# A change to a kernel

A Trainium2 kernel in raw Bass. Each change is traced through the code before it is run; then its result is given, and at the end why.

## The inputs

From the reference program:

~~~python
D_MODEL = 2048
BATCH = 1
SEQ = 256
DEPTH = 1
CHUNK = 64
Q_BLOCK = 128
SB_HEADS = 8
SB_HEAD_DIM = 128
D_SB = SB_HEADS * SB_HEAD_DIM
D_CONV = D_MODEL // 2
CONV_WIDTH = 31
D_FF = 4 * D_MODEL
EPS = 1e-6
IN_SPLITS = (D_SB, D_SB, D_SB, D_CONV, D_CONV, D_MODEL, D_MODEL)
D_IN = sum(IN_SPLITS)
MEM_LEN = 256
RMS_EPS = 1e-6
DN_HEAD_DIM = 128
DN_WIDTH = D_MODEL // 2
DN_HEADS = DN_WIDTH // DN_HEAD_DIM
DN_CONV = 4
DN_CHUNK = 64
RW_HEAD_DIM = 64
RW_WIDTH = D_MODEL - DN_WIDTH
RW_HEADS = RW_WIDTH // RW_HEAD_DIM
RW_DECAY_LORA = 64
RW_AAA_LORA = 64
RW_GATE_LORA = 128
RW_GN_EPS = 64e-5
DN_COLS = 4 * DN_WIDTH + 2 * DN_HEADS
RW_COLS = 3 * RW_WIDTH + RW_DECAY_LORA + RW_AAA_LORA + RW_GATE_LORA
IN_COLS = DN_COLS + RW_COLS
XA_HEADS = 4
XA_HEAD_DIM = 128
XA_WIDTH = XA_HEADS * XA_HEAD_DIM
FFN_HIDDEN = 4 * D_MODEL
_drawn_inputs = setup_inputs
def setup_inputs(seed=0):
    out = dict(first_inputs(seed))
    for name, value in second_inputs(seed + 1).items():
        if name != "x":
            out[name + "_2"] = value
    return out
def setup_inputs(seed=0):
    import zlib
    import numpy as np
    out = dict(_drawn_inputs(seed))
    spreads = {}
    factors = {'g_conv_ln': 3.865,
     'b_conv_ln': 4.654,
     'g_post_mix': 3.362,
     'g_pre_mlp': 3.772,
     'g_post_mlp': 4.06,
     'mix_norm_w_2': 4.854,
     'dn_norm_w_2': 64.0,
     'rw_w2_2': 64.0,
     'rw_a0_2': 5.393,
     'rw_a2_2': 5.964,
     'rw_k_k_2': 64.0,
     'rw_k_a_2': 8.0,
     'rw_ln_w_2': 175.908,
     'rw_ln_b_2': 200.0,
     'xa_norm_w_2': 42.911,
     'mem_norm_w_2': 43.053,
     'ffn_norm_w_2': 35.328,
     'final_norm_w_2': 21.082}
    for name, (base, spread) in spreads.items():
        noise = np.random.default_rng([zlib.crc32(name.encode()), seed]).standard_normal(out[name].shape)
        drawn = base * np.exp(spread * noise) if base else spread * noise
        out[name] = jnp.asarray(drawn.astype(out[name].dtype))
    for name, factor in factors.items():
        out[name] = (out[name] * factor).astype(out[name].dtype)
    return out
~~~

## The kernel

This version passes the check below. Parts that the changes do not touch are left out, as marked.

~~~python
from contextlib import ExitStack
import numpy as np
import concourse.bass as bass
from concourse import mybir
F32 = mybir.dt.float32
F32R = mybir.dt.float32r
ALU = mybir.AluOpType
ACT = mybir.ActivationFunctionType
AX = mybir.AxisListType
P = 128
T = 256
D = 2048
DT = D // P
EPS = 1e-6
PAD = 4
COLS = T + PAD
# ... lines 17 to 39 left out
LEVELS = 7
HALF = P // 2
# ... lines 42 to 47 left out
    before = (i[:, None] < i[None, :]).astype(np.float32)
# ... lines 49 to 51 left out
    return np.concatenate([np.eye(P, dtype=np.float32), np.ones((P, P), np.float32), later, before, big, incl, head],
                          axis=1)
# ... lines 54 to 60 left out
    out.append(np.concatenate([np.eye(HALF, dtype=np.float32)] * 2, axis=0))
    return np.stack(out, axis=1)
# ... lines 63 to 65 left out
        self.k0, self.x_from, self.bias, self.tiles, self.norm = k0, x_from, bias, tiles, norm
        self.tokens = kind in ("tokens", "tokens add")
        self.last = self.tokens and k0 == (FF_PIECES - 1) * D
# ... lines 69 to 71 left out
        self.b0, self.s0, self.sum0, self.sq0 = plan.blocks, plan.slabs, plan.sums, plan.squares
# ... lines 73 to 88 left out
class Steps:
    def __init__(self, sem, names):
        self.sem, self.names, self.n = sem, names, 0
    def at(self, name, r=0):
        return r * len(self.names) + self.names.index(name) + 1
    def done(self, ins, name, r=0):
        self.n += 1
        assert self.at(name, r) == self.n, (name, r, self.names[(self.n - 1) % len(self.names)])
        ins.then_inc(self.sem, 1)
    def wait(self, eng, name, r=0):
        eng.wait_ge(self.sem, self.at(name, r))
# ... lines 100 to 103 left out
def build_program(nc, a, out):
    plan = Plan()
    ctx = ExitStack()
    with ctx:
# ... lines 108 to 115 left out
        def sem(name):
            return ctx.enter_context(nc.semaphore(name))
# ... lines 118 to 130 left out
        work = at("work", [P, 64, COLS], F32)
# ... lines 132 to 141 left out
        def v1(name, i=0):
# ... lines 143 to 181 left out
        att_z, att_zs, att_ln, att_sp, att_s, att_t = [sem("att_" + n) for n in ("z", "zs", "ln", "sp", "s", "t")]
# ... lines 183 to 185 left out
        ln_sum, ln_mid, ln_sq, ln_var, ln_std = [sem("ln_" + n) for n in ("sum", "mid", "sq", "var", "std")]
# ... lines 187 to 195 left out
        def dve_link(ins):
            seq["dve"] += 1
            ins.then_inc(dve_seq, 1)
            nc.vector.wait_ge(dve_seq, seq["dve"])
# ... lines 200 to 203 left out
        def run_blocks(eng, n, unroll, body, after=None, each=None):
# ... lines 205 to 260 left out
        def take_half(act, g, i, v):
# ... lines 262 to 269 left out
            else:
                for t in range(2):
                    c = g.bias + 2 * (i * g.unroll + v) + t
                    ins = nc.scalar.activation(half[:, t], pg[:, par, t, T:2 * T], ACT.Identity,
                                               bias=vec[:, bass.ds(c, 1)])
                ins.then_inc(half_out, 1)
        def gemm_act(act, g, after=None, follows=None, each=None, left=0, after_first=False):
# ... lines 277 to 364 left out
        def gemm_dve(dve, g, after=None, follows=None, each=None, left=0, ahead=None):
# ... lines 366 to 377 left out
        def tokens_slab(pe, g, par, j, slot, s):
            first, last = j == 0, j == g.groups - 1
# ... lines 380 to 395 left out
        def gemm_pe(pe, g, after=None, x_tiles=None, of=None, each=None, begun=0):
# ... lines 397 to 451 left out
        def first_act(act, j):
            act.wait_ge(resid_in[j], 16)
            for k in range(4 * j, 4 * j + 4):
                nc.scalar.activation(xb[:, k, 0:T], resid[:, k], ACT.Copy, scale=v1("g_pre_mix", k)).then_inc(first_hi, 1)
# ... lines 456 to 475 left out
        def norm_root(act, n):
# ... lines 477 to 481 left out
            nc.scalar.activation(rs[:, :], rs[:, :], ACT.Exp, scale=-0.5).then_inc(norm_rs, 1)
# ... lines 483 to 500 left out
        def mem_act(act, k):
# ... lines 502 to 504 left out
            nc.scalar.activation(xb[:, k, 0:T], work[:, MEM + k, PAD:COLS], ACT.Copy,
                                 scale=v2("mem_norm_w_2", k)).then_inc(mem_hi, 1)
# ... lines 507 to 511 left out
        def mem_root_act(act):
# ... lines 513 to 515 left out
            nc.scalar.activation(rs_mem, rs_mem, ACT.Exp, scale=-0.5).then_inc(mem_rs, 1)
# ... lines 517 to 558 left out
        def token_std_act(act, g, n):
# ... lines 560 to 564 left out
            nc.scalar.activation(token_std, token_tot, ACT.Sqrt, scale=1.0 / D, bias=EPS).then_inc(token_sd, 1)
# ... lines 566 to 623 left out
        def gained_act(act, n, m, gain, k):
            nc.scalar.activation(xa[:, k, 0:T], resid[:, k], ACT.Copy, scale=gain(k)).then_inc(norm_hi, 1)
# ... lines 626 to 689 left out
        def y_weight_act(act, k, weight):
            y = work[:, YS + k, PAD:COLS]
            nc.scalar.activation(y, y, ACT.Copy, scale=weight(k)).then_inc(y_weighted, 1)
# ... lines 693 to 711 left out
        def y_scale_dve(dve, e, q, n):
            norm_rs_dve(dve, n)
            dve.wait_ge(y_weighted, DT * e + 4 * q + 4)
            root = rs
            nc.vector.tensor_tensor(y4(q), y4(q), root[:, None, :].to_broadcast([P, 4, T]), ALU.mult).then_inc(y_ready, 1)
# ... lines 717 to 727 left out
        def next_act(act, e, n, q, weight):
            if not e:
                wait_added(act, e, q)
            for k in range(4 * q, 4 * q + 4):
                if e:
                    act.wait_ge(acc_tile, k + 1)
                nc.scalar.activation(xa[:, k, 0:T], resid[:, k], ACT.Copy, scale=weight(k)).then_inc(norm_hi, 1)
# ... lines 735 to 810 left out
        def att_act(act, m):
# ... lines 812 to 817 left out
            if m % 2 == 0:
# ... lines 819 to 825 left out
                act_link(nc.scalar.activation(la[:, :], la[:, :], ACT.Exp, scale=-1.0))
                nc.scalar.activation(la[:, :], la[:, :], ACT.Ln, bias=1.0).then_inc(att_ln, 1)
            else:
                act.wait_ge(att_t, h + 1)
                nc.scalar.activation(la[:, :], zs[:, :], ACT.Exp).then_inc(att_a, 1)
        def att_dve(dve, m):
# ... lines 832 to 838 left out
            if m % 2 == 0:
# ... lines 840 to 844 left out
                dve_link(nc.vector.scalar_tensor_tensor(out=la[:, :], in0=zs[:, :], scalar=0.0, in1=la[:, :],
                                                        op0=ALU.max, op1=ALU.add))
                nc.vector.tensor_tensor(diag(la), diag(la), both("before"), ALU.mult).then_inc(att_sp, 1)
            else:
                dve.wait_ge(att_s, h + 1)
                dve_link(nc.vector.tensor_tensor(zs[:, :], zs[:, :], ps[1][:, 0:3 * P], ALU.subtract))
# ... lines 851 to 869 left out
        def ln_act(act, m):
# ... lines 871 to 873 left out
            if m == 2:
                act.wait_ge(ln_var, 1)
                act_link(nc.scalar.activation(rs[:, :], ps[1][:, 0:T], ACT.Ln, scale=1.0 / CV, bias=EPS))
                nc.scalar.activation(rs[:, :], rs[:, :], ACT.Exp, scale=-0.5).then_inc(ln_std, 1)
            if m in (3, 4):
                act.wait_ge(ln_y, 1)
                for c in range(4 * (m - 3), 4 * (m - 2)):
                    ins = nc.scalar.activation(work[:, 16 + c, PAD:COLS], work[:, TY + c, PAD:COLS], ACT.Sigmoid,
                                               scale=v1("g_conv_ln", c), bias=v1("b_conv_ln", c))
# ... lines 883 to 890 left out
        def ln_dve(dve, m):
# ... lines 892 to 895 left out
            if m == 3:
                dve.wait_ge(ln_y, 1)
                for c in range(8):
                    ins = nc.vector.tensor_scalar(work[:, TK + c, PAD:COLS], work[:, TY + c, PAD:COLS],
                                                  v1("g_conv_ln", c), v1("b_conv_ln", c), ALU.mult, ALU.add)
# ... lines 901 to 910 left out
        def pair(x, m, a0=0, a1=T):
            return x[:, 2 * m:2 * m + 2, a0:a1]
        def gate_act(act, t0, m, done):
            nc.scalar.activation(pair(gates(t0), m), pair(gates(t0), m), ACT.Sigmoid).then_inc(done, 1)
        def merge_act(act, m):
            if m >= 0:
                act.wait_ge(merged, m + 1)
                nc.scalar.activation(pair(xa, m), pair(gates(TGS), m), ACT.Copy).then_inc(merged_hi, 1)
        def merge_dve(dve, m):
            if m >= 1:
                dve.wait_ge(merged_hi, m)
                nc.vector.tensor_tensor(pair(xa, m - 1, T, 2 * T), pair(gates(TGS), m - 1),
                                        pair(xa, m - 1).bitcast(F32), ALU.subtract).then_inc(x_ready, 2)
            if m < 8:
                dve.wait_ge(evacuated, g_cvo.b0 + m + 3)
                nc.vector.tensor_tensor(pair(gates(TGS), m), pair(gates(TGS), m), pair(gates(TGC), m),
# ... lines 927 to 935 left out
        DQ, DK, DV, DZ, RR, RK, RV, RL, RG, GA, GB = 0, 8, 16, 24, 32, 40, 48, 56, 57, 58, 59
        g_dn = Gemm(plan, "dn", w2in, D, 0, 1024, xa, "normed", (work, DQ, PAD), norm=4)
        g_gab = Gemm(plan, "gab", w2in, D, 4096, BW, xa, "normed", (work, GA, PAD), tiles=1, norm=4)
        g_vz = Gemm(plan, "dn vz", w2in, D, 1024, 3072, xa, "normed", (work, DK, PAD), norm=4)
# ... lines 940 to 954 left out
        masks = over("masks", [P, LEVELS, HALF], "work", 60 * COLS * 4)
        dnc = over("dnc", [P, 24, T], "xb", 0)
        slot = lambda name, n: over(name, [P, 8, P], "xb", 4096 * n)
        dn_at_, dn_n, dn_e, dn_v = (slot(f"dn_{x}", n) for n, x in ((0, "attn"), (1, "n"), (6, "e"), (7, "v")))
        dn_xx = over("dn_xx", [P, 2, 2, 4, HALF], "xb", 4096 * 2)
        dn_xt = slot("dn_xt", 3)
        dn_nm, dn_tt = (over(f"dn_{x}", [P, 8, HALF], "xb", 4096 * n) for n, x in ((4, "nm"), (5, "tt")))
        dn_eq = over("dn_eq", [P, 4, P], "xb", 4096 * 2)
# ... lines 963 to 996 left out
        rw_xx = [over(f"rw_xx{c}", [P, 2, 2, 4, HALF], "xa", byte) for c, byte in enumerate((8192, 12288, 28672))]
# ... lines 998 to 1004 left out
        rw_g2 = over("rw_g2", [P, 1024], "xa", 20480)
        xs = over("xs", [P, 8, T], "work", 16 * COLS * 4)
# ... lines 1007 to 1015 stand in the diff
        half4 = lambda n: ps[n][:, 0:T].rearrange("p (b c) -> p b c", b=4)
        upper4 = lambda n: ps[2 * n][:, T:2 * T].rearrange("p (b c) -> p b c", b=4)
        update = lambda n: p4[:, 2 * n:2 * n + 2, T:T + P].rearrange("p x (b c) -> p x b c", b=4)
# ... lines 1019 to 1027 left out
        swapped = ((LOW, HIGH), (HIGH, LOW))
        def inverse_pe(pe, S, r, upper, nm, xx, tt):
            last = LEVELS - 1
# ... lines 1031 to 1037 stand in the diff
                        if l == last:
                            ins = nc.tensor.matmul(half4(2 * n)[LOW, m], lhsT=upper[:, 4 * n + m], rhs=xx[LOW, n, 0, m],
                                                   start=True, stop=True)
                            continue
                        for h, o in swapped:
                            if l:
                                ins = nc.tensor.matmul(half4(2 * n)[o, m], lhsT=nm[l % len(nm)][h, 4 * n + m], rhs=xx[h, n, 0, m],
                                                       start=True, stop=True)
                            else:
                                ins = nc.tensor.matmul(half4(2 * n)[h, m], lhsT=nm[0][h, 4 * n + m], rhs=const("ident")[h, h],
                                                       start=True, stop=True)
                    S.pe.done(ins, f"t{l}{s_}", r)
# ... lines 1050 to 1052 left out
                for s_, (n, four) in FOUR.items():
                    S.act.wait(pe, f"t{l}{s_}", r)
                    for m in range(4):
                        if l == last:
                            ins = nc.tensor.matmul(upper4(n)[LOW, m], lhsT=tt[LOW, 4 * n + m], rhs=xx[LOW, n, 1, m],
# ... lines 1058 to 1065 left out
                    S.pe.done(ins, f"u{l}{s_}", r)
                yield
        def inverse_act(act, S, r, xx, tt, xt):
            yield
            for l in range(1, LEVELS):
                h = slice(0, P) if l + 1 < LEVELS else LOW
                for s_, (n, four) in FOUR.items():
                    S.pe.wait(act, f"t{l}{s_}", r)
                    if l > 1:
                        S.pe.wait(act, f"u{l - 1}{s_}", r)
                    S.act.done(nc.scalar.activation(tt[h, four], half4(2 * n)[h], ACT.Copy), f"t{l}{s_}", r)
                if l + 1 == LEVELS:
                    S.dve.wait(act, f"u{l - 1}b", r)
                    for h, o in swapped:
                        ins = nc.scalar.activation(xt[h, :, h].rearrange("p (n m) c -> p n m c", n=2), xx[o, :, 1], ACT.Copy)
                    S.act.done(ins, "xt", r)
                yield
                yield
        mask = lambda l: masks[:, l, None, :].to_broadcast([P, 4, HALF])
        eye = masks[:, LEVELS - 1, None, :].to_broadcast([P, 4, HALF])
        def inverse_m0_dve(S, r, n_, nm):
            for s_, (n, four) in FOUR.items():
                S.dve.done(nc.vector.tensor_tensor(nm[0][:, four], n_[:, four, LOW], mask(0), ALU.mult), f"m0{s_}", r)
        def inverse_x0_dve(dve, S, r, nm, xx):
            S.dve.wait(dve, "m0b", r)
            for h, o in swapped:
                ins = nc.vector.tensor_tensor(xx[o, :, 1], masks[h, LEVELS - 1, None, None, :].to_broadcast([HALF, 2, 4, HALF]),
                                              nm[0][h].rearrange("p (n m) c -> p n m c", n=2), ALU.subtract)
            dve_link(ins)
        def inverse_dve(dve, S, r, n_, nm, xx, xt):
            last = LEVELS - 1
# ... lines 1097 to 1105 stand in the diff
                if not l:
                    continue
                for s_, (n, four) in FOUR.items():
                    S.dve.wait(dve, f"u{l - 1}{s_}", r)
                    S.pe.wait(dve, f"u{l}{s_}", r)
                    if l < last:
                        x = both_alternate(xx, n, l)
                        ins = nc.vector.tensor_tensor(x, x, update(n).rearrange("p x b (q s) -> p x (b q) s", s=1 << l),
                                                      ALU.subtract)
                    else:
# ... lines 1116 to 1121 stand in the diff
                self.pe, self.dve, self.act = (Steps(sem(f"{name}_{e}"), x) for e, x in
                                               (("pe", pe), ("dve", dve), ("act", act)))
        all4 = p4[:, :, :].rearrange("p a (b c) -> p (a b) c", b=2)
        dn_tap, dn_acc, dn_sig, dn_silu = [sem("dn_" + n) for n in ("tap", "acc", "sig", "silu")]
        z_sig, z_done = sem("z_sig"), sem("z_done")
        dn_block = lambda m: g_dn.b0 + m if m < g_dn.blocks else g_vz.b0 + m - g_dn.blocks
        conv_at = lambda m: {10: 22, 11: 18}.get(m, 2 * m)
        def silu_dve(dve, m):
# ... lines 1130 to 1135 stand in the diff
            for j in range(1, 4):
                for c in (2 * m, 2 * m + 1):
                    acc = dnc[:, conv_at(m) + c % 2]
# ... lines 1139 to 1147 left out
        def tap_act(act, m):
            act.wait_ge(evacuated, dn_block(m) + 3)
            if m == 11:
                act.wait_ge(dn_silu, 10)
            for c in (2 * m, 2 * m + 1):
                ins = nc.scalar.activation(dnc[:, conv_at(m) + c % 2], work[:, c, PAD - 3:PAD - 3 + T], ACT.Copy,
                                           scale=v2("dn_conv_w_2", c))
            ins.then_inc(dn_tap, 1)
        def conv_act(act, m):
            act.wait_ge(dn_acc, m + 1)
            pair = slice(2 * m, 2 * m + 2)
            nc.scalar.activation(work[:, pair, PAD:COLS], dnc[:, conv_at(m):conv_at(m) + 2], ACT.Sigmoid).then_inc(dn_sig, 1)
# ... lines 1160 to 1163 left out
                act.wait_ge(z_done, v)
            nc.scalar.activation(shift_d[:, :, :], z_pair(v), ACT.Sigmoid).then_inc(z_sig, 1)
        def z_dve(dve, v):
# ... lines 1167 to 1174 stand in the diff
                z_dve(dve, v - 9)
        def vz_act(act, v):
            if 1 <= v <= 8:
# ... lines 1178 to 1180 left out
            if v < 8:
                tap_act(act, 4 + v)
            if v == 4:
# ... lines 1184 to 1190 stand in the diff
        def l2_square(act, pair):
            act.wait_ge(dn_silu, pair + 5)
            for h in (2 * pair, 2 * pair + 1):
                ins = nc.scalar.activation(l2_sq(h), work[:, DQ + h:DQ + h + 9:8, PAD:COLS], ACT.Square)
            L2.act.done(ins, f"sq{pair % 2}", pair // 2)
        def l2_sum(pe, b):
            L2.act.wait(pe, "sq1", b)
            for n in range(4):
                ins = nc.tensor.matmul(ps[n].rearrange("p (a b) -> p a b", a=2), lhsT=const("ones"), rhs=l2_sq(4 * b + n),
                                       start=True, stop=True)
            L2.pe.done(ins, "sum", b)
# ... lines 1202 to 1219 stand in the diff
            act.wait_ge(masks_in, 32)
            GT.act.done(nc.scalar.activation(gb, ga, ACT.Sigmoid), "beta")
            GT.dve.wait(act, "dt")
            act_link(nc.scalar.activation(s8, ga, ACT.Abs))
            act_link(nc.scalar.activation(s8, s8, ACT.Exp, scale=-1.0))
            GT.act.done(nc.scalar.activation(s8, s8, ACT.Ln, bias=1.0), "ln")
            GT.act.done(nc.scalar.activation(ea[0:2 * DN_H, :], al[:, 0:1], ACT.Exp), "ea")
            yield from skip(9)
            GT.pe.wait(act, "gc")
            GT.act.done(nc.scalar.activation(eg, ps[3][:, 0:16], ACT.Exp), "eg")
# ... lines 1230 to 1236 left out
        def gates_dve(dve):
# ... lines 1238 to 1241 left out
            GT.act.wait(dve, "ln")
# ... lines 1243 to 1252 left out
            GT.act.wait(dve, "eg")
            GT.dve.done(nc.vector.tensor_copy(gc, ps[3][:, 0:16]), "gc")
            GT.dve.wait(dve, "gc")
# ... lines 1256 to 1262 stand in the diff
            GT.dve.wait(pe, "g")
            GT.act.wait(pe, "beta")
            for c in range(2):
                for n, x in enumerate((s8, gb)):
# ... lines 1267 to 1277 left out
            L2.act.wait(pe, "ln", 0)
            l2_sum(pe, 1)
# ... lines 1280 to 1287 stand in the diff
            return work[:, tile, PAD + c * P:PAD + (c + 1) * P]
        def dn_pe(pe, r):
            H = 4 * r
# ... lines 1291 to 1293 left out
            else:
                L2.act.wait(pe, "ln", 1)
            for n, (hh, c) in enumerate(units):
                col = gc[:, 8 * c + H + hh:8 * c + H + hh + 1]
                nc.tensor.transpose(q2(0, n), col.to_broadcast([P, P]), const("ident"))
            for n, (hh, c) in enumerate(units):
                col = gt[:, 16 + 8 * c + H + hh:16 + 8 * c + H + hh + 1]
                ins = nc.tensor.transpose(q2(2, n), col.to_broadcast([P, P]), const("ident"))
# ... lines 1302 to 1308 stand in the diff
                ins = nc.tensor.matmul(q2(0, n), lhsT=k, rhs=k, start=True, stop=True)
# ... lines 1310 to 1315 stand in the diff
            yield
            DN.dve.wait(pe, "n2", r)
            pe.wait_ge(dn_silu, 10 + 2 * r)
            for n, (hh, c) in enumerate(units):
                ins = nc.tensor.transpose(q2(2, n), chunk(DV + H + hh, c), const("ident"))
            DN.pe.done(ins, "v", r)
            DN.dve.wait(pe, "attn", r)
            for hh in range(4):
                ins = nc.tensor.transpose(q2(0, hh), chunk(DK + H + hh, 0), const("ident"))
# ... lines 1325 to 1327 left out
            yield from inverse_pe(pe, DN, r, dn_n[LOW, :, HIGH], [dn_nm], dn_xx, dn_tt)
            DN.act.wait(pe, "xt", r)
            DN.dve.wait(pe, f"u{LEVELS - 1}b", r)
            for hh in range(4):
                ins = nc.tensor.matmul(q2(0, hh), lhsT=dn_xt[:, 2 * hh], rhs=dn_v[:, 2 * hh], start=True, stop=True)
            DN.pe.done(ins, "v0", r)
            yield
            DN.act.wait(pe, "v0", r)
            for hh in range(4):
                ins = nc.tensor.matmul(q2(1, hh), lhsT=dn_k0[:, hh], rhs=dn_v0[:, hh], start=True, stop=True)
            DN.pe.done(ins, "s1", r)
            yield
            DN.act.wait(pe, "s1", r)
            for hh in range(4):
                ins = nc.tensor.matmul(q2(2, hh), lhsT=chunk(DK + H + hh, 1), rhs=dn_s1[:, hh], start=True, stop=True)
# ... lines 1343 to 1345 left out
            for hh in range(4):
                ins = nc.tensor.matmul(q2(3, hh), lhsT=dn_xt[:, 2 * hh + 1], rhs=dn_v[:, 2 * hh + 1], start=True, stop=True)
# ... lines 1348 to 1353 stand in the diff
                nc.tensor.matmul(o(1), lhsT=dn_s1[:, hh], rhs=chunk(DQ + H + hh, 1), start=True, stop=False)
                ins = nc.tensor.matmul(o(1), lhsT=dn_v1[:, hh], rhs=dn_at_[:, 2 * hh + 1], start=False, stop=True)
            DN.pe.done(ins, "o", r)
            yield
        def dn_act(act, r):
            H = 4 * r
            DN.pe.wait(act, "row", r)
            for n, (hh, c) in enumerate(units):
                col = gc[:, 8 * c + H + hh:8 * c + H + hh + 1]
                ins = nc.scalar.activation(dn_e[:, n], quad(0)[:, n], ACT.Relu, scale=-1.0, bias=col)
            DN.act.done(ins, "min", r)
            DN.act.wait(act, "min", r)
            DN.act.done(nc.scalar.activation(dn_e[:, :, :], dn_e[:, :, :], ACT.Exp, scale=-1.0), "e", r)
            DN.act.done(nc.scalar.activation(dn_eq[:, :, :], quad(0)[:, 1:8:2, :], ACT.Exp), "eq", r)
            yield from skip(4 if r else 5)
            DN.pe.wait(act, "v", r)
            for n, (hh, c) in enumerate(units):
                beta = gt[:, 16 + 8 * c + H + hh:16 + 8 * c + H + hh + 1]
                ins = nc.scalar.activation(dn_v[:, n], quad(2)[:, n], ACT.Copy, scale=beta)
            DN.act.done(ins, "v", r)
            DN.pe.wait(act, "k", r)
            for hh in range(4):
                ins = nc.scalar.activation(dn_k0[:, hh], quad(0)[:, hh], ACT.Copy, scale=dn_e[:, 2 * hh, P - 1:P])
            DN.act.done(ins, "k", r)
            yield
            for i, _ in enumerate(inverse_act(act, DN, r, dn_xx, dn_tt, dn_xt)):
# ... lines 1380 to 1382 left out
            four = lambda n: ps[n].rearrange("p (b c) -> p b c", b=4)
            for name, bank, to in (("v0", 0, dn_v0), ("s1", 1, dn_s1), ("v1", 3, dn_v1)):
                DN.pe.wait(act, name, r)
                DN.act.done(nc.scalar.activation(to[:, :, :], four(bank), ACT.Copy), name, r)
                yield
                if name == "s1":
                    yield
            yield
        def dn_dve(dve, r):
            H = 4 * r
            if not r:
                dve_link(nc.vector.memset(dn_xt[HIGH, :, LOW], 0.0))
            yield
            DN.act.wait(dve, "e", r)
            DN.dve.done(nc.vector.tensor_tensor(dn_e[:, :, :], dn_e[:, :, :],
                                                const("incl")[:, None, :].to_broadcast([P, 8, P]), ALU.mult), "mask", r)
            yield from skip(1 if r else 2)
            DN.dve.wait(dve, "mask", r)
            DN.pe.wait(dve, "kk", r)
            DN.dve.done(nc.vector.tensor_tensor(dn_n[:, :, :], quad(0), dn_e[:, :, :], ALU.mult), "n", r)
            DN.dve.wait(dve, "n", r)
            nc.vector.tensor_tensor(dn_n[LOW], dn_n[LOW], quad(2)[LOW], ALU.mult)
            DN.dve.done(nc.vector.tensor_tensor(dn_n[HIGH, :, LOW], dn_n[HIGH, :, HIGH], quad(2)[HIGH, :, HIGH], ALU.mult),
                        "n2", r)
# ... lines 1407 to 1423 stand in the diff
            DN.pe.wait(dve, "m1", r)
            for hh in range(4):
                ins = nc.vector.scalar_tensor_tensor(out=dn_v[:, 2 * hh + 1], in0=quad(2)[:, hh],
                                                     scalar=nbeg[:, 8 + H + hh:8 + H + hh + 1], in1=dn_v[:, 2 * hh + 1],
# ... lines 1428 to 1430 left out
            yield
            DN.pe.wait(dve, "o", r)
# ... lines 1433 to 1438 stand in the diff
            for j in range(8):
                ins = nc.tensor.matmul(all4[:, j], lhsT=const(ones), rhs=src[:, j], start=True, stop=True)
            return ins
        def dnf_pe(pe):
            yield
            DF.act.wait(pe, "sq")
            DF.pe.done(eight("ones", dn_sq), "sum")
            yield
        def dnf_act(act):
# ... lines 1448 to 1450 left out
            DF.pe.wait(act, "sum")
            DF.act.done(nc.scalar.activation(dn_rr[:, :, :], all4, ACT.Ln, scale=1.0 / 128, bias=EPS), "ln")
            DF.act.wait(act, "ln")
            DF.act.done(nc.scalar.activation(dn_rr[:, :, :], dn_rr[:, :, :], ACT.Exp, scale=-0.5), "root")
            yield
        def dnf_dve(dve):
            yield from skip(3)
            DF.act.wait(dve, "root")
# ... lines 1459 to 1479 left out
        def rest_of(gen):
            for _ in gen:
                pass
        rw_r, rw_k, rw_v = (work[:, t:t + 8, PAD:COLS] for t in (RR, RK, RV))
        RP = Trio("rwp", ["wa0", "wa1", "kk", "bonus", "bt", "vt01", "vt23", "b2"],
                  ["scan0", "scan1", "sc", "k", "kk", "ba", "alpha", "beta", "bonus", "kappa", "rho", "bn", "bn3"],
                  ["tanh", "wa0", "wa1", "kkr", "sq", "kf", "max", "ln", "root", "em", "ep", "bonus", "bt", "kt", "vt01",
# ... lines 1487 to 1494 left out
        def shift_dve(dve, g, first, shifted, m):
            dve.wait_ge(evacuated, g.b0 + m + 3)
            t0 = first + 2 * m
            dve_link(nc.vector.tensor_tensor(shift_d[:, :, :], work[:, t0:t0 + 2, PAD - 1:COLS - 1],
# ... lines 1499 to 1510 left out
        def rw_turn_pe(out, x, odd):
            if not odd:
                return nc.tensor.transpose(out, x, const("ident"))
            for p, h in enumerate((LOW, HIGH)):
                ins = nc.tensor.matmul(out[h], lhsT=x[:, (HIGH, LOW)[p]], rhs=const("ident"), start=True, stop=True)
# ... lines 1516 to 1521 left out
        def rwp_pe(pe):
            DF.act.wait(pe, "ln")
            pe.wait_ge(lora_in, 16 * 4)
            RP.act.wait(pe, "tanh")
            for h in range(2):
                if h:
                    RP.act.wait(pe, "wa0")
                for j in range(4):
                    for n, half_ in enumerate((slice(0, 64), slice(64, P))):
# ... lines 1531 to 1545 left out
            for n, src in enumerate((rw_beta, rw_k)):
# ... lines 1547 to 1553 left out
        def rwp_act(act):
            def gates_in(h):
                RP.pe.wait(act, f"wa{h}")
                for j in range(4):
                    i = 4 * h + j
                    nc.scalar.activation(rw_c[:, 2 * i:2 * i + 2, 1:P + 1], all4[:, j].rearrange("p (c t) -> p c t", c=2),
                                         ACT.Sigmoid, bias=v2("rw_w0_2", i))
                    ins = nc.scalar.activation(rw_a[:, i], all4[:, 4 + j], ACT.Sigmoid, bias=v2("rw_a0_2", i))
# ... lines 1562 to 1570 left out
            for j in range(8):
                ins = nc.scalar.activation(rw_kk[:, j], rw_k[:, j], ACT.Copy, scale=v2("rw_k_k_2", j))
# ... lines 1573 to 1578 left out
            for j in range(8):
                ins = nc.scalar.activation(rw_kf[:, j], rw_a[:, j], ACT.Identity, scale=v2("rw_k_a_2", j),
                                           bias=omka[:, j:j + 1])
# ... lines 1582 to 1584 left out
            RP.act.done(nc.scalar.activation(rw_d[:, :, :], all4, ACT.Relu, bias=-1e-24), "max")
            RP.act.wait(act, "max")
            RP.act.done(nc.scalar.activation(rw_d[:, :, :], rw_d[:, :, :], ACT.Ln, bias=1e-24), "ln")
            yield
            RP.act.wait(act, "ln")
            RP.act.done(nc.scalar.activation(rw_d[:, :, :], rw_d[:, :, :], ACT.Exp, scale=-0.5), "root")
            yield
            RP.dve.wait(act, "sc")
            RP.act.done(nc.scalar.activation(rw_em[:, :, :], rw_c[:, :, :], ACT.Exp, scale=RW_DECAY), "em")
            yield
            RP.dve.wait(act, "k")
            RP.act.done(nc.scalar.activation(rw_ep[:, :, :], rw_c[:, :, :], ACT.Exp, scale=-RW_DECAY), "ep")
# ... lines 1597 to 1605 left out
        def rwp_dve(dve):
# ... lines 1607 to 1627 left out
            RP.act.wait(dve, "root")
# ... lines 1629 to 1663 left out
        TOP = LEVELS - 1
# ... lines 1665 to 1669 left out
        RX = Steps(sem("rw_x0"), ["cut", "eye", "x0"])
# ... lines 1671 to 1690 left out
        def rw_inverse_pe(pe, r):
            x = rw_xx[r % 3]
            for l in range(1, TOP):
                for s_, (n, four) in FOUR.items():
# ... lines 1695 to 1697 left out
                    else:
                        RX.wait(pe, "x0", r)
# ... lines 1700 to 1731 left out
        def rw_inverse_dve(dve, r):
            x = rw_xx[r % 3]
            for l in range(1, TOP):
                yield
                for s_, (n, four) in FOUR.items():
# ... lines 1737 to 1739 left out
                    last = l + 1 == TOP
# ... lines 1741 to 1830 left out
        def tail_pe(pe, r):
# ... lines 1832 to 1841 left out
            RT.act.wait(pe, "s1", r)
# ... lines 1843 to 1927 left out
        def tail_act(act, r):
# ... lines 1929 to 1940 left out
            RT.pe.wait(act, "s1", r)
# ... lines 1942 to 1944 left out
            RT.act.wait(act, "s1", r)
# ... lines 1946 to 2044 left out
        def rwn_pe(pe):
# ... lines 2046 to 2051 left out
            RN.act.wait(pe, "ln")
# ... lines 2053 to 2058 left out
        def rwn_act(act):
# ... lines 2060 to 2065 left out
            RN.act.wait(act, "ln")
# ... lines 2067 to 2070 left out
        def rwn_dve(dve):
# ... lines 2072 to 2076 left out
            RN.act.wait(dve, "root")
# ... lines 2078 to 2093 left out
        XA_ = Trio("xat", ["s0", "v", "p0", "p1", "s1", "o0", "o1", "p2", "o2", "p3", "o3"],
                   ["nmax0", "div0", "div1", "p0", "p1", "nmax1", "lo0", "lo1", "div2", "p2", "div3", "p3", "lo2", "lo3"],
                   ["exp0", "exp1", "v", "hi0", "hi1", "exp2", "exp3", "hi2", "hi3"])
        four = lambda q: slice(4 * q, 4 * q + 4)
        two = lambda h: slice(2 * h, 2 * h + 2)
# ... lines 2099 to 2165 left out
        def xat_exp(act, h):
            XA_.dve.wait(act, f"nmax{h // 2}")
            for i in range(2 * h, 2 * h + 2):
                ins = nc.scalar.activation(xs[:, i], all4[:, i], ACT.Exp, scale=XA_D ** -0.5, bias=xm[:, i:i + 1],
# ... lines 2170 to 2192 left out
        def xat_max(dve, q):
            XA_.pe.wait(dve, f"s{q}")
            dve_link(nc.vector.tensor_reduce(xm[:, four(q)], all4[:, four(q)], AX.X, ALU.max))
            XA_.dve.done(nc.vector.tensor_scalar(xm[:, four(q)], xm[:, four(q)], -XA_D ** -0.5, None, ALU.mult), f"nmax{q}")
        def xat_div(dve, h):
            inverse = xm[:, 8 + 2 * h:10 + 2 * h]
            XA_.act.wait(dve, f"exp{h}")
            dve_link(nc.vector.reciprocal(inverse, inverse))
# ... lines 2201 to 2231 left out
        def _(sp):
# ... lines 2233 to 2249 left out
        def _(pool):
# ... lines 2251 to 2259 left out
                    mem_pool(pool, 2 * k + 1)
            norm_pool(pool, 1, mem_pairs)
            for q in (1, 3):
# ... lines 2263 to 2268 stand in the diff
                pool.dma_start(rw_lw[h][64:P, :], a["rw_a2_2"][:, 512 * h:512 * h + 512]).then_inc(lora_in, 16)
            for r in range(4):
                rw_pool(pool, r)
# ... lines 2272 to 2279 left out
        def _(act):
# ... lines 2281 to 2302 left out
            for c in range(8):
                ins = nc.scalar.activation(work[:, TB + c, PAD:COLS], work[:, TB + c, PAD:COLS], ACT.Sigmoid,
                                           bias=v1("b_in", 32 + c))
# ... lines 2306 to 2350 left out
            root = root_later(act, 2, 3)
            for g, n in zip(ff1, ff1[1:] + [g_dn]):
                gemm_act(act, g, token_beside_act(act, g) if g is ff1[-1] else None, follows=n,
                         each=step_of(root) if g is ff1[0] else None, left=2 if n is g_dn else 0, after_first=n is g_dn)
# ... lines 2355 to 2391 left out
            root = ffn_steps()
            for g, n in zip(ff2, ff2[1:] + [None]):
                gemm_act(act, g, token_beside_act(act, g) if g is ff2[-1] else None, follows=n,
                         each=step_of(root) if g is ff2[0] else None)
# ... lines 2396 to 2398 left out
            for h in range(2):
                x = outs[:, 0, 4 * h:4 * h + 4]
                nc.scalar.activation(x, x, ACT.Copy, scale=token_inv[:, 0:1]).then_inc(out_act, 1)
        @block.vector
        def _(dve):
# ... lines 2404 to 2407 left out
            dve_link(nc.vector.memset(work[:, :, 0:PAD], 0.0))
# ... lines 2409 to 2411 left out
            def first_norm():
                yield from fold_steps(dve, 0, 0)
                yield from skip(11)
                for k in range(DT + 2):
# ... lines 2416 to 2419 left out
                    if k < DT:
                        if k >= 2:
                            dve.wait_ge(x_ready, DT + k - 1)
                        nc.vector.scalar_tensor_tensor(out=x_tmp[:, k % 2], in0=resid[:, k], scalar=v1("g_pre_mix", k),
# ... lines 2424 to 2430 left out
            dve_link(nc.vector.memset(u[:, :, 0:UPAD], 0.0))
            dve.wait_ge(glu_sig, 1)
            for c in range(8):
                ins = nc.vector.scalar_tensor_tensor(out=u[:, c, UPAD:UCOLS], in0=work[:, TA + c, PAD:COLS],
                                                     scalar=v1("b_in", 24 + c), in1=work[:, TB + c, PAD:COLS],
                                                     op0=ALU.add, op1=ALU.mult)
            dve_link(ins)
# ... lines 2438 to 2552 left out
        def _(pe):
# ... lines 2554 to 2652 left out
~~~

## The check

Each version is built for the chip and then run in the instruction-level simulator with its race detector on. The run must end, and the outputs must be finite and agree with the reference within bounds. A version can fail by a data race, a semaphore race, a deadlock, NaN or inf, wrong values, a read of memory that it has not written, or a refusal by the build. The simulator fills memory that was never written with NaN and refuses most reads of bytes that still belong to an earlier tile. The race detector takes semaphore waits and drains, with what follows from them, as order. Queue order serves between TensorE's matmuls and transposes, except in the row-tile case below; on another engine it does not order a compute instruction's write after an earlier compute instruction's read, whatever the distance. It also counts as data races, when nothing orders them, two engines on one PSUM bank and 32-partition quadrant, reads included; two matmuls from different row tiles of one tiling mode into one bank and quadrant; and two Pool instructions in which different Q7 cores both read or both write the same 16 partitions, the cores being counted from each operand's start partition. A wait on an engine's compute instruction covers its earlier compute instructions. Most reads of SBUF or PSUM bytes last written under another tensor's name are refused, padding included.

## Change 1, to the kernel above

~~~diff
--- before.py
+++ after.py
@@ -1007,9 +1007,8 @@
         xp = over("xp", [P, 8, T], "work", 16 * COLS * 4 + 8192)
         xv = over("xv", [P, 4, 2, P], "work", 16 * COLS * 4 + 16384)
         inv_pe = [x + s_ for l in range(LEVELS) for x in ([f"t{l}", f"u{l}"] if l else ["t0"]) for s_ in "ab"]
-        inv_dve = ["m0a", "m0b", "m1a", "u0a", "m1b", "u0b"]
-        for l in range(1, LEVELS):
-            inv_dve += ([f"m{l + 1}a", f"m{l + 1}b"] if l + 2 < LEVELS else []) + [f"u{l}a", f"u{l}b"]
+        inv_dve = ["m0a", "m0b"] + [f"u{l}{s_}" for l in range(LEVELS) for s_ in "ab"]
+        inv_pool = [f"m{l}{s_}" for l in range(1, LEVELS - 1) for s_ in "ab"]
         inv_act = [f"t{l}{s_}" for l in range(1, LEVELS) for s_ in "ab"] + ["xt"]
         FOUR = {"a": (0, slice(0, 4)), "b": (1, slice(4, 8))}
         LOW, HIGH = slice(0, HALF), slice(HALF, P)
@@ -1031,7 +1030,7 @@
             for l in range(LEVELS):
                 for s_, (n, four) in FOUR.items():
                     if l < last:
-                        S.dve.wait(pe, f"m{l}{s_}", r)
+                        (S.pool if l else S.dve).wait(pe, f"m{l}{s_}", r)
                     if l:
                         S.dve.wait(pe, f"u{l - 1}{s_}", r)
                     for m in range(4):
@@ -1097,9 +1096,6 @@
             for l in range(LEVELS):
                 for s_, (n, four) in FOUR.items():
                     S.pe.wait(dve, f"t{l}{s_}", r)
-                    if l + 1 < last:
-                        S.dve.done(nc.vector.tensor_tensor(nm[0][:, four], n_[:, four, LOW], mask(l + 1), ALU.mult),
-                                   f"m{l + 1}{s_}", r)
                     if not l:
                         S.dve.done(nc.vector.tensor_tensor(xx[:, n, 0], eye, half4(2 * n), ALU.subtract), f"u0{s_}", r)
                 yield
@@ -1116,6 +1112,11 @@
                         ins = nc.vector.tensor_scalar(xt[LOW, four, HIGH], upper4(n)[LOW], -1.0, None, ALU.mult)
                     S.dve.done(ins, f"u{l}{s_}", r)
                 yield
+        def mask_pool(pool, S, r, l, n_, nm):
+            S.dve.wait(pool, "n2", r)
+            for s_, (n, four) in FOUR.items():
+                S.pe.wait(pool, f"t{l - 1}{s_}", r)
+                S.pool.done(nc.gpsimd.tensor_tensor(nm[0][:, four], n_[:, four, LOW], mask(l), ALU.mult), f"m{l}{s_}", r)
         class Trio:
             def __init__(self, name, pe, dve, act, pool=None):
                 self.pool = Steps(sem(f"{name}_pool"), pool) if pool else None
@@ -1130,6 +1131,12 @@
             pair = slice(2 * m, 2 * m + 2)
             dve.wait_ge(dn_sig, m + 1)
             nc.vector.tensor_tensor(work[:, pair, PAD:COLS], work[:, pair, PAD:COLS],
+                                    dnc[:, conv_at(m):conv_at(m) + 2], ALU.mult).then_inc(dn_silu, 1)
+        def silu_pool(pool, m):
+            pair = slice(2 * m, 2 * m + 2)
+            pool.wait_ge(dn_sig, m + 1)
+            pool.wait_ge(dn_silu, m)
+            nc.gpsimd.tensor_tensor(work[:, pair, PAD:COLS], work[:, pair, PAD:COLS],
                                     dnc[:, conv_at(m):conv_at(m) + 2], ALU.mult).then_inc(dn_silu, 1)
         def conv_dve(dve, m):
             dve.wait_ge(dn_tap, m + 1)
@@ -1167,8 +1174,6 @@
             dve.wait_ge(z_sig, v + 1)
             nc.vector.tensor_tensor(z_pair(v), z_pair(v), shift_d[:, :, :], ALU.mult).then_inc(z_done, 1)
         def vz_dve(dve, v):
-            if 1 <= v <= 8:
-                silu_dve(dve, 3 + v)
             if v < 8:
                 conv_dve(dve, 4 + v)
             if v >= 9:
@@ -1184,7 +1189,8 @@
                 l2_square(act, 3)
             if v >= 9:
                 z_act(act, v - 9)
-        L2 = Trio("l2", ["sum"], ["done"], ["sq0", "sq1", "ln", "root"])
+        L2 = Trio("l2", ["sum"], ["k"], ["sq0", "sq1", "ln", "root"], ["q"])
+        L2K = Steps(sem("l2_k1"), ["k"])
         GT = Trio("gates2", ["t", "gc"], ["dt", "soft", "g", "t", "gc", "nbeg"], ["beta", "ln", "ea", "eg"])
         l2_rn = work[:, RV:RV + 8, PAD:COLS]
         l2_sq = lambda h: work[:, RR + 2 * h:RR + 2 * h + 2, PAD:COLS]
@@ -1202,18 +1208,29 @@
         def l2_log(act, b):
             L2.pe.wait(act, "sum", b)
             if b:
-                L2.dve.wait(act, "done", b - 1)
+                L2.dve.wait(act, "k", b - 1)
+                L2.pool.wait(act, "q", b - 1)
             L2.act.done(nc.scalar.activation(l2_rn, all4, ACT.Ln, bias=EPS), "ln", b)
         def l2_root(act, b):
             L2.act.wait(act, "ln", b)
-            L2.act.done(nc.scalar.activation(l2_rn, l2_rn, ACT.Exp, scale=-0.5), "root", b)
-        def l2_scale(dve, b):
-            L2.act.wait(dve, "root", b)
-            dve.wait_ge(dn_silu, 2 * b + 6)
-            q, k = (work[:, t + 4 * b:t + 4 * b + 4, PAD:COLS] for t in (DQ, DK))
-            nc.vector.scalar_tensor_tensor(out=q, in0=q, scalar=128 ** -0.5, in1=l2_rn[:, 0:8:2],
-                                           op0=ALU.mult, op1=ALU.mult)
-            L2.dve.done(nc.vector.tensor_tensor(k, k, l2_rn[:, 1:8:2], ALU.mult), "done", b)
+            q, k = l2_rn[:, 0:8:2], l2_rn[:, 1:8:2]
+            nc.scalar.activation(q, q, ACT.Exp, scale=-0.5, bias=float(-0.5 * np.log(128.0)))
+            L2.act.done(nc.scalar.activation(k, k, ACT.Exp, scale=-0.5), "root", b)
+        def l2_scale_k_dve(dve):
+            L2.act.wait(dve, "root", 0)
+            dve.wait_ge(dn_silu, 6)
+            k = work[:, DK:DK + 4, PAD:COLS]
+            L2.dve.done(nc.vector.tensor_tensor(k, k, l2_rn[:, 1:8:2], ALU.mult), "k", 0)
+        def l2_scale_q_pool(pool, b):
+            L2.act.wait(pool, "root", b)
+            pool.wait_ge(dn_silu, 2 * b + 6)
+            q = work[:, DQ + 4 * b:DQ + 4 * b + 4, PAD:COLS]
+            L2.pool.done(nc.gpsimd.tensor_tensor(q, q, l2_rn[:, 0:8:2], ALU.mult), "q", b)
+        def l2_scale_k_pool(pool):
+            L2.act.wait(pool, "root", 1)
+            pool.wait_ge(dn_silu, 8)
+            k = work[:, DK + 4:DK + 8, PAD:COLS]
+            L2K.done(nc.gpsimd.tensor_tensor(k, k, l2_rn[:, 1:8:2], ALU.mult), "k")
         ga, gb, s8 = work[0:2 * DN_H, GA, PAD:COLS], work[0:2 * DN_H, GB, PAD:COLS], dn_s8[0:2 * DN_H, :]
         def gates_act(act):
             blocks_out(act, g_gab)
@@ -1256,7 +1273,7 @@
             GT.dve.done(nc.vector.scalar_tensor_tensor(out=nbeg, in0=gt[:, 16:32], scalar=-1.0, in1=eg, op0=ALU.mult,
                                                        op1=ALU.mult), "nbeg")
             yield from skip(10)
-            l2_scale(dve, 0)
+            l2_scale_k_dve(dve)
             yield from skip(4)
         def gates_pe(pe):
             yield from skip(5)
@@ -1280,8 +1297,8 @@
             yield from skip(2)
         DN = Trio("dn",
                   ["row", "kk", "kq", "v", "k"] + inv_pe + ["v0", "s1", "m1", "v1", "o"],
-                  ["mask", "n", "n2", "attn", "qg"] + inv_dve + ["rhs1", "o"],
-                  ["min", "e", "eq", "v", "k"] + inv_act + ["v0", "s1", "v1"])
+                  ["mask", "n", "n2", "attn"] + inv_dve + ["rhs1", "o"],
+                  ["min", "e", "eq", "v", "k"] + inv_act + ["v0", "s1", "v1"], ["qg"] + inv_pool)
         quad = lambda n: p4[:, n:n + 2, :].rearrange("p a (b c) -> p (a b) c", b=4)
         units = [(hh, c) for hh in range(4) for c in range(2)]
         def chunk(tile, c):
@@ -1302,7 +1319,9 @@
             DN.pe.done(ins, "row", r)
             yield from skip(2 if r else 3)
             if not r:
-                L2.dve.wait(pe, "done", 0)
+                L2.dve.wait(pe, "k", 0)
+            else:
+                L2K.wait(pe, "k")
             DN.act.wait(pe, "eq", r)
             for n, (hh, c) in enumerate(units):
                 k = chunk(DK + H + hh, c)
@@ -1310,6 +1329,7 @@
             DN.pe.done(ins, "kk", r)
             yield
             DN.dve.wait(pe, "n", r)
+            L2.pool.wait(pe, "q", r)
             for n, (hh, c) in enumerate(units):
                 ins = nc.tensor.matmul(q2(0, n), lhsT=chunk(DK + H + hh, c), rhs=chunk(DQ + H + hh, c), start=True, stop=True)
             DN.pe.done(ins, "kq", r)
@@ -1348,6 +1368,7 @@
             DN.pe.done(ins, "v1", r)
             yield
             DN.act.wait(pe, "v1", r)
+            DN.pool.wait(pe, "qg", r)
             for hh in range(4):
                 o = lambda c: p4[:, hh // 2, (hh % 2) * T + c * P:(hh % 2) * T + (c + 1) * P]
                 nc.tensor.matmul(o(0), lhsT=dn_v0[:, hh], rhs=dn_at_[:, 2 * hh], start=True, stop=True)
@@ -1407,17 +1428,14 @@
             DN.pe.wait(dve, "kq", r)
             DN.dve.done(nc.vector.tensor_tensor(dn_at_[:, :, :], quad(0), dn_e[:, :, :], ALU.mult), "attn", r)
             yield
-            DN.act.wait(dve, "eq", r)
-            q1 = work[:, DQ + H:DQ + H + 4, PAD + P:COLS]
-            DN.dve.done(nc.vector.tensor_tensor(q1, q1, dn_eq[:, :, :], ALU.mult), "qg", r)
-            yield
-            DN.dve.wait(dve, "qg", r)
+            yield
+            DN.dve.wait(dve, "n2", r)
+            dve.wait_ge(dn_silu, 10)
+            DN.pool.wait(dve, "qg", r)
             inverse_m0_dve(DN, r, dn_n, [dn_nm])
             inverse_x0_dve(dve, DN, r, [dn_nm], dn_xx)
             yield
-            for i, _ in enumerate(inverse_dve(dve, DN, r, dn_n, [dn_nm], dn_xx, dn_xt)):
-                if i == 5 and not r:
-                    l2_scale(dve, 1)
+            for _ in inverse_dve(dve, DN, r, dn_n, [dn_nm], dn_xx, dn_xt):
                 yield
             yield
             yield
@@ -1433,6 +1451,31 @@
             DN.dve.done(nc.vector.tensor_copy(work[:, DQ + H:DQ + H + 4, PAD:COLS],
                                               p4[:, 0:2, :].rearrange("p a (b c) -> p (a b) c", b=2)), "o", r)
             yield
+        def decayed_q_pool(pool, r):
+            H = 4 * r
+            DN.act.wait(pool, "eq", r)
+            DN.pe.wait(pool, "kq", r)
+            L2.pool.wait(pool, "q", r)
+            q1 = work[:, DQ + H:DQ + H + 4, PAD + P:COLS]
+            DN.pool.done(nc.gpsimd.tensor_tensor(q1, q1, dn_eq[:, :, :], ALU.mult), "qg", r)
+        def dn_pool(pool):
+            for m in range(4, 8):
+                silu_pool(pool, m)
+            l2_scale_q_pool(pool, 0)
+            silu_pool(pool, 8)
+            decayed_q_pool(pool, 0)
+            silu_pool(pool, 9)
+            for l in range(1, LEVELS - 1):
+                mask_pool(pool, DN, 0, l, dn_n, [dn_nm])
+                if l == 2:
+                    silu_pool(pool, 10)
+                if l == 4:
+                    silu_pool(pool, 11)
+                    l2_scale_k_pool(pool)
+            l2_scale_q_pool(pool, 1)
+            decayed_q_pool(pool, 1)
+            for l in range(1, LEVELS - 1):
+                mask_pool(pool, DN, 1, l, dn_n, [dn_nm])
         DF = Trio("dnf", ["sum"], ["o1", "o2", "lo"], ["sq", "ln", "root", "hi"])
         dn_o = work[:, DQ:DQ + 8, PAD:COLS]
         def eight(ones, src):
@@ -2263,6 +2306,7 @@
                 y_add_pool(pool, 0, q)
             blocks_out(pool, g_mv)
             pool.dma_start(a["kv"], work[:, 0:8, PAD:COLS]).then_inc(kv_out, 16)
+            dn_pool(pool)
             pool.wait_ge(dn_silu, 12)
             for h in range(2):
                 pool.dma_start(rw_lw[h][0:64, :], a["rw_w2_2"][:, 512 * h:512 * h + 512]).then_inc(lora_in, 16)
~~~

### Trace

1. The hunks in order.
- Step names: the `m1..m5` steps leave `inv_dve` for a new `inv_pool`.
- `inverse_pe` waits on `S.pool` for masks when `l` is above 0.
- `inverse_dve` loses the mask product. `mask_pool` does it on Pool into `nm[0]`.
- `silu_pool` is new. It works in place on `work`, reads `dnc`, and uses `dn_sig` and `dn_silu`.
- `vz_dve` loses `silu_dve` for m = 4..11.
- L2: the q scaling and the second k scaling go to Pool, with new steps `L2.pool` and `L2K`. The factor 128^-0.5 moves into an Exp bias.
- `gates_dve` calls `l2_scale_k_dve`.
- `DN` gains pool steps `["qg"] + inv_pool`. The PE waits are changed to match.
- `dn_dve` loses the `qg` product and `l2_scale(1)`, and gains three waits before `inverse_m0_dve`.
- `decayed_q_pool` and `dn_pool` are new, and `dn_pool(pool)` is called after the `kv` store.

2. Pool step counts. The names are `qg`, `m1a`, `m1b`, ..., `m5a`, `m5b`: 11 names. Round 0 issues `qg` as 1, m1a as 2 and m5b as 11. Round 1 issues `qg` as 12 and m5b as 22. `dn_pool` calls `decayed_q_pool(0)`, masks 1..5, `decayed_q_pool(1)`, masks 1..5, so every assertion holds. The DVE list has m0a, m0b, u0a..u6b. Removing m1..m5 there matches the removed `done` calls. `L2.pool` counts q as 1 and 2, and `L2K` counts k as 1.

3. `dn_silu` increments. DVE gives 1..4 for m = 0..3. `silu_pool(4)` has `pool.wait_ge(dn_silu, m)` with m = 4, and m = 11 waits for 11. Each increment therefore follows the previous one, and the two engines never add at once. No semaphore race arises here.

4. Operands on Pool. All of them are `work` or `xb` views in SBUF: `dn_n`, `dn_nm`, `masks`, `dnc`, `dn_eq`. None is PSUM, so the rule that GpSimd cannot touch PSUM is kept. The `L2` algebra is exp(-0.5·ln(s) - 0.5·ln 128), equal to s^-0.5 · 128^-0.5, so q keeps its value.

5. Overlay of `dnc` and the dn buffers. Slot 2m starts at byte 2048m of `xb`. m = 4 is at 8192 (`dn_eq`, `dn_xx`), m = 6 and 7 at 12288 to 16384 (`dn_xt`), and m = 8 at 16384 (`dn_nm`). Does DVE overwrite `nm` before Pool has read `dnc` for m = 8? The new `dve.wait_ge(dn_silu, 10)` stands before `inverse_m0_dve` and covers m = 8 and 9. `dn_xx` is overwritten after `DN.pool.wait(dve, "qg", r)`, which covers Pool's read of `dn_eq`. m = 10 and 11 sit at 22528 and 18432, beside `dn_tt` (20480 to 22528) and `dn_nm` (16384 to 18432), without touching either.

6. q and k. `decayed_q_pool` waits for `eq`, for `kq` (PE's read of undecayed q) and for `L2.pool` "q". PE reads decayed q in the "o" products after `DN.pool.wait(pe, "qg", r)`. In round 1 `kk` waits for `L2K`, and `kq` waits for `L2.pool` q. `l2_log(1)` overwrites `l2_rn` only after k and q of batch 0. These accesses are ordered.

7. Could Pool hold ACT in a cycle? `tap_act(11)` waits for `dn_silu` 10, which `silu_pool(9)` gives after `decayed_q_pool(0)`, and that needs ACT's `eq` of round 0. The cycle exists only if ACT queues tap 11 before `eq`. The interleaving of `vz_act` with `dn_act` is in left-out lines, so this is not decided. The slots chosen for m = 10 and 11 avoid `dn_nm` and `dn_tt`, which fits those taps running beside the inverse.

8. Readers of `nm[0]` at level 0. DVE writes it in `inverse_m0_dve` as `m0a` and `m0b`. PE reads it for `t0a` and `t0b`. DVE reads all of it once more in `inverse_x0_dve`: `nm[0][h].rearrange("p (n m) c -> p n m c", n=2)`, two instructions covering both partition halves and all 8 units. These come after `m0b`, and their only completion signal is `dve_link(ins)`, which increments `dve_seq` and is waited on by DVE itself.

9. The overwriter is now Pool. `mask_pool` for l = 1 waits for DVE `n2` and for `t0a`, then writes `nm[0][:, 0:4]`; next it waits for `t0b` and writes `nm[0][:, 4:8]`. Does either wait cover the x0 reads? PE's `t0a` waits at l = 0 only for `m0a`, because `if l:` skips the u wait. `t0b` waits for `m0b`. Both come before the x0 instructions in the DVE stream, so `t0a` and `t0b` can complete while x0 is still reading. `n2` is earlier still.

10. Is there another path from x0 to Pool? Pool's instructions in `dn_pool` before `m1a` in round 0 are `silu_pool(4)` to `silu_pool(9)`, waiting for `dn_sig` and `dn_silu`, `l2_scale_q_pool(0)`, waiting for `root` and `dn_silu`, and `decayed_q_pool(0)`, waiting for `eq`, `kq` and `L2.pool` "q". DVE itself waits for `dn_silu` 10 and `qg` before m0, so all of those precede x0. The first counted DVE step after x0 is `u0a`, and Pool's l = 1 mask waits for no u step. In round 1 the waits before `m1a` are `root`, `dn_silu`, `eq(1)`, `kq(1)`, `L2.pool` "q", `n2` and `t0a`, again all free of x0. The earlier code was protected because the m1 product was on DVE behind `dve_link` of x0. The overview page of the Trainium skill says that engines run in parallel and are ordered only by semaphores, so the move removes that order.

11. Later levels. m2 to m5 wait for `t1` to `t4`, the last PE reads of `nm[0]`, and DVE no longer reads it there. PE `t1` waits for `u0`, so x0 is covered from m2 on. The round 1 `m0` write is behind `DN.pool` qg = 12, which follows m5b of round 0. The hole is confined to m1a and m1b in each round.

12. Ranking. The only printed unordered pair is Pool's write of `nm[0]` for m1a and m1b against DVE's x0 read of it, present in both rounds on every schedule. The possible cycle of step 7 depends on hidden interleaving. The forecast is that the race detector reports a DVE read and a Pool write of `dn_nm`.

Verdict before the run: it fails with a data race (chance of passing: 6 in 100).

### Result

The version failed with a data race.

~~~text
RaceCondition: Single-core race (core 0)
WRITE(dn_nm_75) without proper synchronization with prior op READ(dn_nm_75) which is DVE instruction #1386, but this WRITE is only synchronized with DVE instructions through #1384.
Prior Instruction I-10358 : DVE TensorTensor wait:S[dn_dve]>=6 out=[dt.float32@dn_xx_73_set+65792:[[1024, 64], [512, 2], [1, 256]]] in=[dt.float32@masks_67_set+384:[[448, 64], [0, 2], [0, 4], [1, 64]], dt.float32@dn_nm_75_set:[[512, 64], [1, 512]]] op=AluOpType.subtract 
Current Instruction I-3180 :  PL TensorTensor wait:S[dn_pe]>=6 out=[dt.float32@dn_nm_75_set:[[512, 128], [1, 256]]] in=[dt.float32@dn_n_70_set:[[1024, 128], [128, 4], [1, 64]], dt.float32@masks_67_set+64:[[448, 128], [0, 4], [1, 64]]] op=AluOpType.mult  update:S[dn_pool]++1
~~~

## Trying a fix

Steps 8 to 11 found it. The message's READ is DVE #1386, the first x0 subtract, waiting for `dn_dve` 6 (`m0b`); its WRITE is Pool's `m1a`, waiting for `dn_pe` 6 (`t0a`). A wait for `u0a`, the first counted step after x0, supplies the order for both mask halves.

~~~diff
--- before.py
+++ after.py
@@ -1114,5 +1114,5 @@
                 yield
         def mask_pool(pool, S, r, l, n_, nm):
-            S.dve.wait(pool, "n2", r)
+            S.dve.wait(pool, "u0a" if l == 1 else "n2", r)
             for s_, (n, four) in FOUR.items():
                 S.pe.wait(pool, f"t{l - 1}{s_}", r)
~~~

DVE reaches `u0a` only after `dve_link` of x0, so its step covers both x0 reads and `n2` in each round. `u0a` needs only `t0a`, which needs `m0a`, so no cycle arises through Pool, and no step count changes. What remains is what the race hid: the order of `silu_pool(10)` and `silu_pool(11)` with ACT, and the reuse of `l2_rn`, which rest on left-out lines. Chance of passing: 72 in 100.

The patched version passed the check.

The pass confirms that waiting for `u0a` removes the reported race; the patched version was not run on a chip. The patch cures the fault but over-orders: `m1a` and `m1b` can no longer overlap DVE's `u0a` subtract. Counting x0 itself would be narrower. The forecast's "`u0a` needs only `t0a`" is too narrow: DVE also issues it behind `m0b` and the `dve_link` wait. The products stay on Pool.

## Why change 1 failed

The deciding rule is in the Trainium skill's overview page: engines run in parallel, are ordered only through semaphores, and unsynced access to the same memory is a real hazard. Before the change, the m1 product stood on DVE behind the wait of `dve_link`, so x0 had finished reading. A chip could compute x0 from the level 1 mask product (not run).

The trace in hindsight. The forecast of the trace was right. Steps 8 to 10 decided it, and they hold. The counts of step 2 recount as given: 11 Pool names, `qg` 1 and 12, `m5b` 11 and 22. The bytes in step 5 recount too. Step 7's possible ACT cycle rested on left-out lines. The patched version leaves those lines as they are and passes, so the cycle does not arise there. Step 7's "only if" is too narrow: `kq` also needs DVE's `n`, so `conv_dve(11)`, which waits for tap 11, would close a cycle too if DVE queued it before `n`. That order also lies in left-out lines, and the pass shows no such cycle. The pass likewise supports steps 3, 5, 6 and 11 in the simulator. The message shows round 0's `m1a` pair; the `m1b` pair and round 1 follow from the code and are not printed.

To carry over. When a product that overwrites a shared buffer moves to another engine, list every reader of the buffer's old contents, including those on the old engine, and check that the new engine's waits, directly or through other engines' waits, are met only after each of them has finished.
